# A change to a kernel

A Trainium2 kernel in raw Bass. Each change is traced through the code before it is run; then its result is given, and at the end why.

## The inputs

From the reference program:

~~~python
D_MODEL = 1024
BATCH = 1
SEQ = 256
DEPTH = 2
CHUNK = 64
N_A_LAYERS = DEPTH // 2
N_B_LAYERS = DEPTH - N_A_LAYERS
GMLP_BLOCK = 128
GMLP_WIDTH = D_MODEL
GMLP_GROUPS = 8
GMLP_GROUP_DIM = GMLP_WIDTH // GMLP_GROUPS
N_HEADS = 16
HEAD_DIM = D_MODEL // N_HEADS
LEFT_CHUNKS = 8
BAND = (LEFT_CHUNKS + 1) * CHUNK
PAD = LEFT_CHUNKS * CHUNK
REL_CLIP = 128
REL_SIZE = 2 * REL_CLIP + 1
D_FF = ((8 * D_MODEL // 3 + 127) // 128) * 128
CONV_WIDTH = 3
EPS = 1e-6
NEG_INF = -1e30
PLE_DIM = 256
SB_HEADS = 8
SB_HEAD_DIM = 64
SB_WIDTH = SB_HEADS * SB_HEAD_DIM
RW_HEADS = 8
RW_HEAD_DIM = 64
RW_WIDTH = RW_HEADS * RW_HEAD_DIM
RW_DECAY_LORA = 64
RW_AAA_LORA = 64
RW_GATE_LORA = 160
RW_GN_EPS = 64e-5
RW_IN = 3 * RW_WIDTH + RW_DECAY_LORA + RW_AAA_LORA + RW_GATE_LORA
HYB_IN = 3 * SB_WIDTH + RW_IN
HYB_OUT = SB_WIDTH + RW_WIDTH
MLA_HEADS = 16
MLA_NOPE = 64
MLA_ROPE = 32
MLA_V = 64
MLA_Q_RANK = 384
MLA_KV_RANK = 256
MLA_DOWN = MLA_Q_RANK + MLA_KV_RANK + MLA_ROPE
def setup_inputs(seed=0):
    out = dict(first_inputs(seed))
    for name, value in second_inputs(seed + 1).items():
        if name != "x":
            out[name + "_2"] = value
    return out
def setup_inputs(seed=0):
    import zlib
    import numpy as np
    out = dict(_drawn_inputs(seed))
    spreads = {}
    factors = {'a_v_norm_g': 5.007,
     'a_b_s': 7.592,
     'kv_norm_g': 8.0,
     'b_norm_g': 8.0,
     'f_conv_b': 5.26,
     'ffn_conv_b_2': 8.0,
     'ple_gate_norm_2': 5.866,
     'rw_a0_2': 4.227,
     'rw_k_k_2': 2.999,
     'rw_ln_w_2': 3.168,
     'rw_ln_b_2': 8.0,
     'mla_q_norm_2': 8.0,
     'mla_kv_norm_2': 5.198}
    for name, (base, spread) in spreads.items():
        noise = np.random.default_rng([zlib.crc32(name.encode()), seed]).standard_normal(out[name].shape)
        drawn = base * np.exp(spread * noise) if base else spread * noise
        out[name] = __import__('jax').numpy.asarray(drawn.astype(out[name].dtype))
    for name, factor in factors.items():
        out[name] = (out[name] * factor).astype(out[name].dtype)
    return out
~~~

## The kernel

This version passes the check below. Parts that the changes do not touch are left out, as marked.

~~~python
from contextlib import ExitStack
import numpy as np
import concourse.bass as bass
from concourse import mybir
F32 = mybir.dt.float32
F32R = mybir.dt.float32r
I32 = mybir.dt.int32
ALU = mybir.AluOpType
ACT = mybir.ActivationFunctionType
AX_X = mybir.AxisListType.X
P = 128
T = 256
D = 1024
KD = D // P
FF = 2816
KF = FF // P
# ... lines 17 to 28 left out
MLA_SCALE = 96 ** -0.5
DECAY = -float(np.exp(np.float64(-0.5)))
_PLAN = [("gm_u", 2), ("gm_v", 4), ("gm_w", 2), ("gm_o", 4), ("up0", 22), ("dn0", 11),
         ("at_k", 4), ("at_q", 4), ("at_v", 4), ("at_o", 4), ("up1", 22), ("dn1", 11),
         ("hy", 14), ("hy_o", 4), ("up2", 22), ("dn2", 11), ("pl_p0", 1), ("pl_g0", 4),
         ("ml_d", 3), ("ml_k", 2), ("ml_v", 1), ("ml_q", 3), ("ml_o", 4),
         ("up3", 22), ("dn3", 11), ("pl_p1", 1), ("pl_g1", 4)]
C0, NCH = {}, 0
for _name, _n in _PLAN:
    C0[_name] = NCH
    NCH += _n
_VECS = [("a_norm", 8), ("a_vnorm", 8), ("kv_norm", 8), ("b_norm", 8), ("f_norm0", 8), ("f_norm1", 8),
         ("cw0", 132), ("cw1", 132), ("cb0", 44), ("cb1", 44), ("fin1", 8),
         ("at_norm0", 8), ("at_norm1", 8), ("ff_norm0", 8), ("ff_norm1", 8),
# ... lines 43 to 46 left out
         ("eps", 1), ("gn_eps", 1), ("freq", 1), ("turn", 1), ("phase", 1), ("ln256", 1)]
VC, NV = {}, 0
for _name, _n in _VECS:
# ... lines 50 to 65 stand in the diff
BESIDE = 8
def source(c):
    if c < 2:
# ... lines 69 to 75 left out
    if c in (C0["hy"] + 9, C0["hy"] + 10):
        return 2 * C0["hy"] + 19 - c
# ... lines 78 to 84 left out
LOOPED = ((2, C0["at_q"] // RING), ((C0["at_o"] + RING - 1) // RING, (C0["hy"] + 9) // RING),
          ((C0["hy"] + 10) // RING + 1, C0["ml_d"] // RING),
# ... lines 87 to 91 left out
def build(nc, stream, x_t, vecs, wst, bsp, rel, hyc, w0, lora, mlc, pos, p_t, out):
    with ExitStack() as ctx:
        def sem(name):
            return ctx.enter_context(nc.semaphore(name))
        def sb(name, shape, dt=F32, where=ctx):
            return where.enter_context(nc.sbuf_tensor(name, shape, dt))
        raw = [sb(f"raw{i}", [P, CHUNK]) for i in range(RING)]
        w_hi = [sb(f"w_hi{i}", [P, CHUNK], F32R) for i in range(RING)]
        w_lo = [sb(f"w_lo{i}", [P, CHUNK], F32R) for i in range(RING)]
        hT = sb("hT", [P, KD, T])
# ... lines 102 to 107 stand in the diff
        xB = sb("xB", [P, KD, 2, T], F32R)
        with ExitStack() as ph:
            xt = sb("xt", [P, KD, T], where=ph)
# ... lines 111 to 117 left out
            with ExitStack() as f:
                uT = sb("uT", [P, KD, T], where=f)
                vnat = sb("vnat", [P, 2, D], where=f)
# ... lines 121 to 126 left out
            with ExitStack() as f:
                at_qT = sb("at_qT", [P, KD, T], where=f)
                at_k = sb("at_k", [P, KD, T], where=f)
                at_v = sb("at_v", [P, 2, D], where=f)
# ... lines 131 to 134 left out
            with ExitStack() as f:
# ... lines 136 to 138 left out
                ml_v = sb("ml_v", [P, 2, D], where=f)
# ... lines 140 to 148 left out
            xt_flat = xt[:].rearrange("p k t -> p (k t)")
# ... lines 150 to 159 left out
            with ExitStack() as f:
                hcon = sb("hcon", [P, HCON], where=f)
                w0_wlal = sb("w0_wlal", [P, 768], where=f)
# ... lines 163 to 168 stand in the diff
            slot += [sb(f"slot{i}", [P, RBLK, T], where=f) for i in range(12, 16)]
        w0b, wlal = w0_wlal[:, 0:512], w0_wlal[:, 512:768]
# ... lines 171 to 177 left out
        ps = ctx.enter_context(nc.psum_tensor("ps", [P, 8, 512], F32))
        eye, ones = eye_ones[:, 0:P], eye_ones[:, P:2 * P]
        def half(bank, h):
            return ps[:, bank, T * h:T * h + T]
        def col(name, j=0, n=1):
            return vec[:, VC[name] + j:VC[name] + j + n]
        def dcol(name, j, off):
            if isinstance(j, int):
                return col(name, off + j)
# ... lines 187 to 202 left out
        h_updated = sem("h_updated")
        sq_made = sem("sq_made")
        ss_summed = sem("ss_summed")
# ... lines 206 to 211 stand in the diff
        raw_hi = sem("raw_hi")
        raw_lo = sem("raw_lo")
        raw_scaled = sem("raw_scaled")
        dve_own = sem("dve_own")
        act_own = sem("act_own")
# ... lines 217 to 258 left out
        def wait_mat(eng, i, n, but=None):
            for order, s in ((BY_ACT, mat_act), (BY_DVE, mat_dve)):
                if i in order and s is not but:
                    eng.wait_ge(s, sum(EVACS.get(j, 1) * 2 for j in order[:order.index(i)]) + n)
# ... lines 263 to 266 left out
            return slot[(1, 0, 2)[i]][:, b, :]
        def hy_bank(g):
# ... lines 269 to 274 stand in the diff
            return slot[i][:].rearrange("p b t -> p (b t)")
        class Own:
            def __init__(self, eng, s):
                self.eng, self.s, self.n = eng, s, 0
            def mark(self, ins):
                ins.then_inc(self.s, 1)
                self.n += 1
                return self.n
            def wait(self, n=None):
                self.eng.wait_ge(self.s, self.n if n is None else n)
        class Chunk:
            def __init__(self, first, it=None):
                self.first, self.it, self.slot = first, it, first % RING
            def count(self, more):
                return self.first + more if self.it is None else self.it * RING + (self.first + more)
            def landed(self):
                n = 16 * (self.first // RING + 1)
                return n if self.it is None else self.it * 16 + n
            def ahead(self):
                if self.it is None and self.first + AHEAD >= NCH:
                    return None
                return Chunk(self.first + AHEAD, self.it)
# ... lines 297 to 301 left out
        def wait_up(eng, g):
            if g in ends_chunk:
                eng.wait_ge(chunk_used, ends_chunk[g] + 1)
            else:
                eng.wait_ge(up_done, g + 1 - sum(e < g for e in ends_chunk))
        @block.sync
        def _(sp):
# ... lines 309 to 312 left out
            for b in range(2):
                sp.dma_start(hT[:, 2 * b:2 * b + 2], x_t[:, 2 * b:2 * b + 2]).then_inc(x_landed[b], 16)
            sp.dma_start(*half_chunk(0, 1)).then_inc(raw_landed[0], 16)
            for b in range(2, 4):
                sp.dma_start(hT[:, 2 * b:2 * b + 2], x_t[:, 2 * b:2 * b + 2]).then_inc(x_landed[b], 16)
# ... lines 318 to 336 left out
            for b in range(4):
                sp.wait_ge(xt_made, FINAL_XT + 2 * b + 2)
                sp.dma_start(out[:, 2 * b:2 * b + 2], xt[:, 2 * b:2 * b + 2]).then_inc(stored, 16)
            sp.wait_ge(stored, 64)
        @block.gpsimd
        def _(pool):
            def add_squares(n):
                pool.wait_ge(sq_made, 4 * n + 2)
                nc.gpsimd.tensor_tensor(xt[:, 0:2, :], xt[:, 0:2, :], xt[:, 2:4, :], ALU.add).then_inc(sq_added, 1)
                if n in FOLDED:
                    pool.wait_ge(sq_made, 4 * n + 3)
                    pool.wait_ge(sq_added, ADDED_BY[n] + 1)
                    nc.gpsimd.tensor_tensor(xt[:, 0:2, :], xt[:, 0:2, :], xt[:, 4:6, :], ALU.add).then_inc(sq_added, 1)
            nc.gpsimd.memset(wsT[:, 0, :], 0.0).then_inc(cleared, 1)
            add_squares(N_GM)
            pool.wait_ge(sq_added, ADDED_BY[N_GM] + 2)
            pool.wait_ge(gm_landed, 32)
            nc.gpsimd.memset(wsT[64:128, :, 0:64], 0.0).then_inc(gm_masked, 1)
            add_squares(N_FF0)
            add_squares(N_AT)
            pool.wait_ge(h_updated, 8)
            pool.dma_start(at_bias[:], rel).then_inc(bias_landed, 16)
            pool.wait_ge(sq_added, ADDED_BY[N_AT] + 2)
# ... lines 360 to 366 stand in the diff
            add_squares(N_HY)
# ... lines 368 to 374 stand in the diff
            pool.dma_start(ml_pos[:], bass.AP(pos.tensor, 0, [[0, P], [1, T]])).then_inc(ml_landed, 16)
# ... lines 376 to 382 stand in the diff
        @block.scalar
        def _(act):
            own = Own(act, act_own)
# ... lines 386 to 391 left out
            def inverse_root(dst, sums, width, made):
                own.mark(nc.scalar.activation(dst, sums, ACT.Ln, bias=col("eps"), scale=1.0 / width))
                own.wait()
                nc.scalar.activation(dst, dst, ACT.Exp, scale=-0.5).then_inc(made, 1)
# ... lines 396 to 402 stand in the diff
                    nc.scalar.preload_act_table_set("natural_log_exp_and_others")
                act.wait_ge(h_updated, 4 * (n - 1) + b + 1)
                if n in EARLY:
                    round_early(n, b)
                nc.scalar.activation(xt[:, 2 * b:2 * b + 2, :], hT[:, 2 * b:2 * b + 2, :],
                                     ACT.Square).then_inc(sq_made, 1)
            def square_norm(n):
                for b in range(4):
                    square(n, b)
                root_norm(n)
            def root_norm(n):
                act.wait_ge(ss_summed, n + 1)
                inverse_root(rs[:], half(4, 0), D, rs_made)
            def round_unit(o, dst, u):
                lo, hi = UNITS[u]
                act.wait_ge(xt_made, 8 * o + hi)
                nc.scalar.activation(dst[:, lo:hi, 0, :], xt[:, lo:hi, :], ACT.Copy).then_inc(x_hi_made, 1)
# ... lines 420 to 422 left out
            def split_and_square(name, n):
# ... lines 424 to 429 left out
                root_norm(n)
            def ffn(f, n):
                c0, base, both = C0[f"up{f}"], PAIRS * f, f < 2
                goff = KF if both else 0
                def linear(acc, bank, q, off):
                    for b in range(2):
                        j = 2 * q + b if isinstance(q, int) else q * 2 + b
                        last = nc.scalar.activation(acc[:, b, :], half(bank, b), ACT.Identity,
                                                    bias=dcol(f"cb{f}", j, off),
                                                    scale=dcol(f"cw{f}", j, off + 2 * (goff + KF)))
# ... lines 440 to 521 left out
            def square_x(b):
                nc.scalar.activation(xt[:, 2 * b:2 * b + 2, :], hT[:, 2 * b:2 * b + 2, :], ACT.Square).then_inc(sq_made, 1)
# ... lines 524 to 533 left out
            own.wait()
# ... lines 535 to 538 left out
            own.wait()
# ... lines 540 to 558 left out
            nc.scalar.activation(vnat[:, 1, :], vnat[:, 1, :], ACT.Copy, scale=gm_rs[:, 1:2]).then_inc(gm_scaled, 1)
# ... lines 560 to 578 left out
            def qkv_copy(g):
                act.wait_ge(chunk_used, C0["at_k"] + g + 1)
                two = ps[:, g if g < 4 else g % 2, :].rearrange("p (b t) -> p b t", b=2)
                if g < 4:
                    ins = nc.scalar.activation(at_k[:, 2 * g:2 * g + 2, :], two, ACT.Copy)
                elif g < 8:
                    ins = nc.scalar.activation(at_qT[:, 2 * (g - 4):2 * (g - 4) + 2, :], two, ACT.Copy, scale=0.125)
                else:
                    ins = nc.scalar.activation(at_v[:, :, T * (g - 8):T * (g - 7)], two, ACT.Copy)
                ins.then_inc(qkv_evac, 1)
            for g in range(5):
                if g >= early:
                    split_hi(Chunk(C0["at_k"] + g).ahead())
                else:
                    act.wait_ge(raw_scaled, SCALED_AT[N_AT] + g + 1)
# ... lines 594 to 633 left out
            round_o(0, 6)
            round_o(0, 7)
# ... lines 636 to 647 stand in the diff
                if u >= 2:
                    act.wait_ge(after_made, u - 1)
                buf, z = sb_l[u % 2][:], ps[:, 4 + 2 * (u % 2):6 + 2 * (u % 2), 0:384]
                own.mark(nc.scalar.activation(buf, z, ACT.Abs))
                own.wait()
                own.mark(nc.scalar.activation(buf, buf, ACT.Exp, scale=-1.0))
                own.wait()
# ... lines 655 to 661 left out
            def decay(dst, i, sign):
                cums = ps[:, 2:6, :].rearrange("p b (t i n) -> p b t i n", t=2, i=2)
                nc.scalar.activation(slot[dst][:].rearrange("p b (t n) -> p b t n", t=2), cums[:, :, :, i, :], ACT.Exp,
                                     scale=sign).then_inc(decay_made, 1)
            def hy_copy(g):
                act.wait_ge(chunk_used, c0 + g + 1)
                if g < EARLY[N_HY][1]:
                    act.wait_ge(raw_scaled, SCALED_AT[N_HY] + g + 1)
                two = ps[:, hy_bank(g), :].rearrange("p (b t) -> p b t", b=2)
                if g < 8:
                    for b in range(2 if g < 7 else 1):
                        last = nc.scalar.activation(mixed_block(2 * g + b), half(hy_bank(g), b), ACT.Copy,
                                                    scale=om_mu[:, 2 * g + b:2 * g + b + 1])
                    last.then_inc(hy_lin, 1)
                elif g in (8, 10):
                    nc.scalar.activation(sb_q[:, g - 8:g - 6, :], two, ACT.Copy, scale=0.125).then_inc(hy_evac, 1)
# ... lines 678 to 696 left out
            nc.scalar.activation(slot[9][:], slot[8][:], ACT.Square).then_inc(kk_sq, 1)
# ... lines 698 to 710 left out
            own.wait()
            nc.scalar.activation(slot[9][:], slot[9][:], ACT.Exp, scale=-0.5, bias=col("ln256")).then_inc(kk_rn, 1)
# ... lines 713 to 766 left out
            for b in range(2):
                act.wait_ge(yc_made, b + 1)
                nc.scalar.activation(slot[13][:, 2 * b:2 * b + 2, :], slot[12][:, 2 * b:2 * b + 2, :],
                                     ACT.Square).then_inc(y_sq, 1)
            for b in range(2):
# ... lines 772 to 775 left out
                own.wait()
                nc.scalar.activation(slot[14][:, 2 * b:2 * b + 2, :], slot[14][:, 2 * b:2 * b + 2, :], ACT.Exp,
                                     scale=-0.5).then_inc(y_rstd, 1)
# ... lines 779 to 792 left out
            def ple(i):
# ... lines 794 to 797 left out
                for b in range(4):
# ... lines 799 to 802 left out
                    nc.scalar.activation(pl_sq[:, 2 * b:2 * b + 2, :], ps[:, b, :].rearrange("p (b t) -> p b t", b=2),
                                         ACT.Square).then_inc(e_evac, 1)
# ... lines 805 to 807 left out
                for g in range(4):
# ... lines 809 to 812 left out
                    if g >= 2:
                        act.wait_ge(h_updated, 4 * (n if i == 0 else n) + g - 1)
# ... lines 815 to 828 left out
            def latent(s):
                act.wait_ge(raw_scaled, SCALED_AT[N_ML] + s + 1)
# ... lines 831 to 833 left out
                nc.scalar.activation(xt[:, b:b + n, :], two, ACT.Square).then_inc(c_evac, 1)
                if s < 2:
                    nc.scalar.activation(xA[:, 3 + s, 0, :], half(s, 1 - s), ACT.Copy,
                                         scale=col("c_norm", s)).then_inc(kv_hi, 1)
# ... lines 838 to 840 left out
            def round_latent(k, nth):
                act.wait_ge(c_made, nth)
                nc.scalar.activation(xA[:, k if k < 3 else k + 2, 0, :], xt[:, k, :], ACT.Copy).then_inc(c_hi, 1)
# ... lines 844 to 847 left out
            def q_copy(m):
                wait_up(act, 12 + m)
                for i in range(2):
                    last = nc.scalar.activation(ml_q[64 * i:64 * i + 64, m, :], half(m % 2, i)[0:64], ACT.Copy,
                                                scale=-MLA_SCALE)
# ... lines 853 to 914 left out
        def _(dve):
            own = Own(dve, dve_own)
            def link(ins):
                own.mark(ins)
                own.wait()
            def split_lo(c):
                if c is None:
                    return
                dve.wait_ge(hi_made, c.count(1))
                nc.vector.tensor_tensor(w_lo[c.slot][:], raw[c.slot][:], w_hi[c.slot][:].bitcast(F32),
                                        ALU.subtract).then_inc(lo_made, 1)
            def root(n):
                dve.wait_ge(rs_made, n + 1)
            def fold_squares(n):
                dve.wait_ge(sq_made, 4 * n + 4)
                dve.wait_ge(sq_added, ADDED_BY[n] + 2)
                nc.vector.tensor_tensor(xt[:, 6:8, :], xt[:, 6:8, :], xt[:, 0:2, :], ALU.add).then_inc(sq_folded, 1)
            def refine(y, sums, width, tmp):
                link(nc.vector.tensor_tensor(tmp, y, y, ALU.mult))
                link(nc.vector.scalar_tensor_tensor(out=tmp, in0=sums, scalar=EPS * width, in1=tmp, op0=ALU.add, op1=ALU.mult))
                link(nc.vector.tensor_scalar(tmp, tmp, -0.5 / width, 1.5, ALU.mult, ALU.add))
                link(nc.vector.tensor_tensor(y, y, tmp, ALU.mult))
            def rest_x(o, dst, u):
                lo, hi = UNITS[u]
                dve.wait_ge(x_hi_made, 5 * o + u + 1)
                nc.vector.tensor_tensor(dst[:, lo:hi, 1, :], xt[:, lo:hi, :], dst[:, lo:hi, 0, :].bitcast(F32),
                                        ALU.subtract).then_inc(x_lo_made, 1)
            def rope_angles():
# ... lines 943 to 948 left out
                link(nc.vector.tensor_copy(ml_ang, ml_pos[:]))
                link(nc.vector.tensor_scalar(ml_ang, ml_ang, col("freq"), None, ALU.mult))
                link(nc.vector.tensor_scalar(ml_n, ml_ang, 1.0 / two_pi, col("turn"), ALU.mult, ALU.add))
                link(nc.vector.tensor_scalar(ml_n, ml_n, magic, None, ALU.add))
                link(nc.vector.tensor_scalar(ml_n, ml_n, magic, None, ALU.subtract))
                for c in (c1, c2, c3):
                    link(nc.vector.scalar_tensor_tensor(out=ml_ang, in0=ml_n, scalar=-c, in1=ml_ang, op0=ALU.mult, op1=ALU.add))
                link(nc.vector.tensor_scalar(ml_ang, ml_ang, col("phase"), None, ALU.add))
                lim = 3.1415925
                nc.vector.tensor_scalar(ml_ang, ml_ang, lim, -lim, ALU.min, ALU.max).then_inc(cs_arg, 1)
# ... lines 959 to 965 stand in the diff
                rest_x(o, dst, 4)
            def rest_early(n, b):
# ... lines 968 to 974 stand in the diff
            def scale_early(n, i, c, bank):
                dve.wait_ge(chunk_used, c + 1)
                two = ps[:, bank, :].rearrange("p (b t) -> p b t", b=2)
                nc.vector.tensor_tensor(two, two, rs[:].unsqueeze(1).broadcast_to([P, 2, T]),
                                        ALU.mult).then_inc(raw_scaled, 1)
            def add_quarter(b, bank):
                nc.vector.tensor_tensor(hT[:, 2 * b:2 * b + 2, :], hT[:, 2 * b:2 * b + 2, :],
                                        ps[:, bank, :].rearrange("p (b t) -> p b t", b=2),
                                        ALU.add).then_inc(h_updated, 1)
            def add_projection(name, n, banks=(4, 5, 6, 7)):
                for g in range(4):
# ... lines 986 to 988 left out
                    if g:
                        rest_early(n, g - 1)
                rest_early(n, 3)
                fold_squares(n)
                split_lo(Chunk(C0[name] + 4).ahead())
            def ffn(f, n):
# ... lines 995 to 999 left out
                def convolve(acc, bank, q, off, nth):
                    for b in range(2):
                        j = q * 2 + b
                        nc.vector.scalar_tensor_tensor(out=acc[:, b, 2:T], in0=half(bank, b)[:, 0:T - 2],
                                                       scalar=dcol(f"cw{f}", j, off), in1=acc[:, b, 2:T],
                                                       op0=ALU.mult, op1=ALU.add).then_inc(tap_done, 1)
                    for b in range(2):
                        j = q * 2 + b
                        dve.wait_ge(tap_done, q * taps + (tap0 + nth + b + 1))
                        last = nc.vector.scalar_tensor_tensor(out=acc[:, b, 1:T], in0=half(bank, b)[:, 0:T - 1],
                                                              scalar=dcol(f"cw{f}", j, off + nblk),
                                                              in1=acc[:, b, 1:T], op0=ALU.mult, op1=ALU.add)
# ... lines 1012 to 1064 left out
                for b in range(4):
# ... lines 1066 to 1070 left out
                    if n + 1 in EARLY and b:
                        rest_early(n + 1, b - 1)
                if n + 1 in EARLY:
# ... lines 1074 to 1079 stand in the diff
            def biased_max(a, m, bias, sign):
                dve.wait_ge(scored, KD * a + m + 1)
                if m >= 3:
                    dve.wait_ge(prob_turned, KD * a + m - 2)
                pr, st = probs[a][m % 3], stats[a]
                for i in range(2):
                    for t, (lo, hi) in enumerate(((0, P), (P, 384))):
                        n = 4 * m + 2 * i + t
                        last = nc.vector.tensor_tensor_reduce(pr[:, i, lo:hi], ps[:, 4 + i, lo:hi], bias(i, t), sign, 3e38,
                                                              ALU.add, ALU.min, st[:, 0, n:n + 1])
                last.then_inc(max_made, 1)
            def normalise(a, m):
                dve.wait_ge(exp_made, KD * a + m + 1)
                pr, st = probs[a][m % 3], stats[a]
                link(nc.vector.reciprocal(st[:, 2, 4 * m:4 * m + 4], st[:, 1, 4 * m:4 * m + 4]))
# ... lines 1095 to 1108 left out
            rest_early(N_GM, 0)
            rest_early(N_GM, 1)
# ... lines 1111 to 1113 left out
            rest_early(N_GM, 2)
            rest_early(N_GM, 3)
# ... lines 1116 to 1130 left out
            def v_sums(g):
                dve.wait_ge(gm_evac, g + 3)
                for t in range(2):
# ... lines 1134 to 1136 left out
                    own.wait()
# ... lines 1138 to 1141 left out
            nc.vector.tensor_reduce(gm_rs[:, 2:4], gm_sum[:].rearrange("p (t g) -> p t g", t=2), AX_X,
                                    ALU.add).then_inc(gm_sums, 1)
# ... lines 1144 to 1146 left out
            for k in range(KD):
# ... lines 1148 to 1161 left out
                nc.vector.tensor_tensor(xt[:, k, :], xt[:, k, :], uT[:, k, :], ALU.mult).then_inc(xt_made, 1)
# ... lines 1163 to 1176 left out
            scale_early(N_AT, 0, C0["at_k"], 0)
            scale_early(N_AT, 1, C0["at_k"] + 1, 1)
            split_lo(Chunk(C0["at_k"] + 1).ahead())
            scale_early(N_AT, 2, C0["at_k"] + 2, 2)
# ... lines 1181 to 1215 left out
            rest_o(0, 6)
            rest_o(0, 7)
# ... lines 1218 to 1238 stand in the diff
            tri = h_tri.unsqueeze(1).unsqueeze(1).broadcast_to([P, 2, 2, P])
            def logs(u):
# ... lines 1241 to 1244 left out
                link(nc.vector.scalar_tensor_tensor(out=sb_ls[u % 2][:], in0=z, scalar=0.0, in1=sb_l[u % 2][:],
                                                    op0=ALU.min, op1=ALU.subtract))
                link(nc.vector.tensor_tensor(sb_l[u % 2][:], sb_ls[u % 2][:], z, ALU.subtract))
                nc.vector.tensor_tensor(diagonal(sb_l[u % 2]), diagonal(sb_l[u % 2]), tri, ALU.mult).then_inc(log_made, 1)
            def add_after(u):
                dve.wait_ge(after_made, u + 1)
                nc.vector.tensor_tensor(sb_ls[u % 2][:], sb_ls[u % 2][:],
                                        ps[:, 4 + 2 * (u % 2):6 + 2 * (u % 2), 0:384], ALU.add).then_inc(arg_made, 1)
# ... lines 1253 to 1259 left out
            def shift(g):
                dve.wait_ge(hy_lin, g + 1)
                for b in range(2 if g < 7 else 1):
                    dst = mixed_block(2 * g + b)
                    last = nc.vector.scalar_tensor_tensor(out=dst[:, 1:T], in0=half(hy_bank(g), b)[:, 0:T - 1],
                                                          scalar=col("rw_mu", 2 * g + b), in1=dst[:, 1:T],
                                                          op0=ALU.mult, op1=ALU.add)
                last.then_inc(hy_mixed, 1)
            dve.wait_ge(hy_landed, 32)
            scale_early(N_HY, 0, c0, 0)
            scale_early(N_HY, 1, c0 + 1, 1)
            shift(0)
            shift(1)
            scale_early(N_HY, 2, c0 + 2, 2)
# ... lines 1274 to 1278 left out
            for b in range(RBLK):
                last = nc.vector.tensor_scalar(slot[8][:, b, :], slot[1][:, b, :], col("rw_kk", b), None, ALU.mult)
# ... lines 1281 to 1283 left out
            for t in range(2):
                dve.wait_ge(w_proj, t + 1)
                nc.vector.tensor_tensor(flat(3)[:, 512 * t:512 * t + 512], ps[:, 2 + t, :], w0b, ALU.add).then_inc(w_arg, 1)
# ... lines 1287 to 1300 left out
            own.wait()
# ... lines 1302 to 1352 left out
            def with_eye(i, dst, factor):
                for b in range(2):
                    dve.wait_ge(mat_done, 2 * i + b + 1)
                    nc.vector.scalar_tensor_tensor(out=part(dst, b), in0=halves(i, b), scalar=float(factor),
                                                   in1=wide(eye64), op0=ALU.mult, op1=ALU.add).then_inc(mat_dve, 1)
# ... lines 1358 to 1369 left out
            for b in range(2):
                nc.vector.scalar_tensor_tensor(out=part(11, b), in0=part(10, b), scalar=-1.0, in1=wide(eye64),
                                               op0=ALU.mult, op1=ALU.add).then_inc(imdt_made, 1)
# ... lines 1373 to 1378 stand in the diff
            split_lo(Chunk(c0 + 13).ahead())
            split_lo(Chunk(C0["hy_o"]).ahead())
# ... lines 1381 to 1383 left out
            for c in range(NRCH):
# ... lines 1385 to 1396 left out
                else:
                    link(nc.vector.tensor_tensor(states[c % 2], states[(c - 1) % 2], small(2), ALU.add))
# ... lines 1399 to 1403 left out
            for b in range(2):
                dve.wait_ge(y_rstd, b + 1)
                for k in (2 * b, 2 * b + 1):
                    own.mark(nc.vector.scalar_tensor_tensor(out=slot[15][:, k, :], in0=slot[12][:, k, :],
                                                            scalar=col("rw_lnw", k), in1=slot[14][:, k, :], op0=ALU.mult,
                                                            op1=ALU.mult))
                own.wait()
                for k in (2 * b, 2 * b + 1):
                    own.mark(nc.vector.scalar_tensor_tensor(out=slot[15][:, k, :], in0=slot[15][:, k, :],
                                                            scalar=col("rw_lnb", k), in1=slot[9][:, k, :], op0=ALU.add,
                                                            op1=ALU.add))
                own.wait()
# ... lines 1416 to 1422 left out
            co = C0["hy_o"]
            for g in range(4):
# ... lines 1425 to 1430 stand in the diff
            rest_early(N_FF2, 3)
            fold_squares(N_FF2)
            split_lo(Chunk(co + 3).ahead())
            root(N_FF2)
            scale_x(OUT_FF2, xB, "ff_norm0")
            ffn(2, N_FF2)
            def ple(i):
                n, o = (N_PL0, OUT_PL0) if i == 0 else (N_PL1, OUT_PL1)
                c0 = C0[f"pl_p{i}"]
                root(n)
                scale_x(o, xA, f"pl_gnorm{i}")
                for evacs, to, by in ((2, 0, 2), (4, 4, 6), (4, 4, 0)):
                    dve.wait_ge(e_evac, 4 * i + evacs)
                    if by == 0:
                        own.wait()
                    added = nc.vector.tensor_tensor(pl_sq[:, to:to + 2, :], pl_sq[:, to:to + 2, :],
                                                    pl_sq[:, by:by + 2, :], ALU.add)
                    if by:
                        own.mark(added)
# ... lines 1450 to 1452 left out
                for k in range(KD):
                    own.mark(nc.vector.scalar_tensor_tensor(out=pl_e[:, k, :], in0=half(k // 2, k % 2),
                                                            scalar=col(f"pl_norm{i}", k), in1=pl_rb[:], op0=ALU.mult,
                                                            op1=ALU.mult))
                own.wait()
                for g in range(4):
# ... lines 1459 to 1462 left out
                    link(nc.vector.tensor_tensor(pl_sg[g % 2][:], pl_sg[g % 2][:], pl_e[:, 2 * g:2 * g + 2, :], ALU.mult))
                    nc.vector.tensor_tensor(hT[:, 2 * g:2 * g + 2, :], hT[:, 2 * g:2 * g + 2, :], pl_sg[g % 2][:],
                                            ALU.add).then_inc(h_updated, 1)
                    if g == 1:
                        split_lo(Chunk(c0 + 3).ahead())
                    if n + 1 in EARLY and g:
                        rest_early(n + 1, g - 1)
                if n + 1 in EARLY:
                    rest_early(n + 1, 3)
# ... lines 1472 to 1480 left out
            def scale_latent(j, nth):
                dve.wait_ge(c_rs, nth)
                refine(ml_rs[j], half(4 + j, 0), (384, 256)[j], ml_pr[1][:, 0, 0:T])
                for k in ((0, 1, 2), (3, 4))[j]:
                    gain = col("q_norm", k) if j == 0 else col("c_norm", k - 3)
                    nc.vector.scalar_tensor_tensor(out=xt[:, k, :], in0=ml_c[:, k, :], scalar=gain, in1=ml_rs[j],
                                                   op0=ALU.mult, op1=ALU.mult).then_inc(c_made, 1)
            def rest_latent(k, nth):
                dve.wait_ge(c_hi, nth)
                x = xA[:, k if k < 3 else k + 2]
                nc.vector.tensor_tensor(x[:, 1, :], xt[:, k, :], x[:, 0, :].bitcast(F32), ALU.subtract).then_inc(c_lo, 1)
# ... lines 1492 to 1566 left out
            add_projection("ml_o", N_FF3, O_BANK)
            root(N_FF3)
            scale_x(OUT_FF3, xB, "ff_norm1")
            ffn(3, N_FF3)
            ple(1)
            root(N_FIN2)
            for k in range(KD):
                nc.vector.scalar_tensor_tensor(out=xt[:, k, :], in0=hT[:, k, :], scalar=col("fin2", k), in1=rs[:],
                                               op0=ALU.mult, op1=ALU.mult).then_inc(xt_made, 1)
        @block.tensor
        def _(pe):
# ... lines 1578 to 1585 left out
            def plain(out, lhsT, rhs, start=True, stop=True):
                return nc.tensor.matmul(out, lhsT, rhs, start=start, stop=stop, skip_group_check=True)
            def weight(c, i, n=1):
                return w_hi[c.slot][:, P * i:P * (i + n)], w_lo[c.slot][:, P * i:P * (i + n)]
# ... lines 1590 to 1616 stand in the diff
                for k in range(KD):
                    if k in between:
                        between[k]()
# ... lines 1620 to 1717 left out
            wide_chunk(in_halves[0], 0, xA, early_ready(N_GM), {4: lambda: pe.wait_ge(lo_made, 1)})
# ... lines 1719 to 1781 left out
            early_pair(N_AT, Chunk(c0), Chunk(c0 + 1), 5)
            wide_chunk(Chunk(c0 + 2), 2, early_tile(N_AT))
# ... lines 1784 to 1802 left out
                pe.wait_ge(o_lo, k + 1)
            wide_chunk(Chunk(C0["at_o"]), 4, xA, ready_o, {2: lambda: mixes(6, 7)})
# ... lines 1805 to 1812 stand in the diff
                    pe.wait_ge(decay_made, 3)
                elif u == 1:
# ... lines 1815 to 1823 left out
            def stick_after(u):
                pe.wait_ge(log_made, u + 1)
                for i in range(2):
                    bank = 4 + 2 * (u % 2) + i
                    plain(ps[:, bank, 0:384], h_after, sb_l[u % 2][:, i, :], stop=False)
                    last = plain(ps[:, bank, P:T], ones, sb_l[u % 2][:, i, T:384], start=False)
# ... lines 1830 to 1840 left out
            c0 = C0["hy"]
# ... lines 1842 to 2007 left out
            def ple(i):
# ... lines 2009 to 2021 left out
                def e_sums():
                    pe.wait_ge(e_folded, i + 1)
                    plain(half(5, 1), ones, pl_sq[:, 4, :], True, False)
                    plain(half(5, 1), ones, pl_sq[:, 5, :], False, True).then_inc(e_ss, 1)
# ... lines 2026 to 2159 left out
                        last.then_inc(chunk_used, 1)
            for g in range(2, 4):
                wide_chunk(Chunk(C0["ml_o"] + g), O_BANK[g], xB)
# ... lines 2163 to 2169 stand in the diff
def _chunks(blocks):
    return blocks.transpose(0, 2, 1, 3).reshape(-1, P, CHUNK)
# ... lines 2172 to 2174 left out
def _by_rows(w):
    n = w.shape[0] // 256
    return w.reshape(n, 2, P, D).transpose(0, 2, 1, 3).reshape(n, P, CHUNK)
# ... lines 2178 to 2183 left out
def _constants():
    i = np.arange(P)
    s = np.arange(64)
    eye, ones = np.eye(P), np.ones((P, P))
    after = (i[:, None] > i[None, :])
# ... lines 2189 to 2197 left out
    hyc = np.concatenate([eye, ones, after, tri, head, head / 64.0, cum, cum_x] + small, 1)
# ... lines 2199 to 2280 left out
~~~

## The check

Each version is built for the chip and then run in the instruction-level simulator with its race detector on. The run must end, and the outputs must be finite and agree with the reference within bounds. A version can fail by a data race, a semaphore race, a deadlock, NaN or inf, wrong values, a read of memory that it has not written, or a refusal by the build. The simulator fills memory that was never written with NaN and refuses most reads of bytes that still belong to an earlier tile. The race detector takes semaphore waits and drains, with what follows from them, as order. Queue order serves between TensorE's matmuls and transposes, except in the row-tile case below; on another engine it does not order a compute instruction's write after an earlier compute instruction's read, whatever the distance. It also counts as data races, when nothing orders them, two engines on one PSUM bank and 32-partition quadrant, reads included; two matmuls from different row tiles of one tiling mode into one bank and quadrant; and two Pool instructions in which different Q7 cores both read or both write the same 16 partitions, the cores being counted from each operand's start partition. A wait on an engine's compute instruction covers its earlier compute instructions. Most reads of SBUF or PSUM bytes last written under another tensor's name are refused, padding included.

## Change 1, to the kernel above

~~~diff
--- before.py
+++ after.py
@@ -50,16 +50,15 @@
     VC[_name] = NV
     NV += _n
 OUT_GATED, OUT_FF0, OUT_KV, OUT_Q, OUT_FF1, OUT_HY, OUT_FF2, OUT_PL0, OUT_FF3, OUT_PL1 = range(10)
-N_GM, N_FF0, N_AT, N_FF1, N_FIN1, N_HY, N_FF2, N_PL0, N_ML, N_FF3, N_PL1, N_FIN2 = range(12)
+N_GM, N_FF0, N_AT, N_FF1, N_HY, N_FF2, N_PL0, N_ML, N_FF3, N_PL1, N_FIN2 = range(11)
 EARLY = {N_GM: ("a_norm", 4), N_FF0: ("f_norm0", 2), N_AT: ("kv_norm", 3), N_FF1: ("f_norm1", 2), N_HY: ("at_norm0", 3),
          N_FF2: ("ff_norm0", 2), N_ML: ("at_norm1", 3), N_FF3: ("ff_norm1", 2)}
 EARLY_AT = {n: i for i, n in enumerate(EARLY)}
 SCALED_AT = {n: sum(c for m, (_, c) in EARLY.items() if m < n) for n in EARLY}
-FOLDED = tuple(n for n in range(12) if n not in (N_FIN1, N_FIN2))
-ADDED_BY = {n: sum(2 if m in FOLDED else 1 for m in range(n)) for n in range(12)}
+FOLDED = tuple(range(N_FIN2))
+ADDED_BY = {n: sum(2 if m in FOLDED else 1 for m in range(n)) for n in range(11)}
 FOLD_AT = {n: i for i, n in enumerate(FOLDED)}
 FINAL_XT = 8 * 10
-FILL = (3, 9)
 GATE_BANK = (4, 6, 7, 5)
 K_BANK, V_BANK, O_BANK = (0, 1, 2, 3, 7, 0, 1, 2), (3, 7, 0, 1), (0, 1, 6, 7)
 UNITS = ((0, 1), (1, 2), (2, 4), (4, 6), (6, 8))
@@ -102,6 +101,7 @@
         vec = sb("vec", [P, NV])
         eye_ones = sb("eye_ones", [P, 2 * P])
         rs = sb("rs", [P, T])
+        hy_gain = sb("hy_gain", [P, KD])
         with ExitStack() as f:
             sb("xB_early", [P, 4, 2, T], where=f)
             xB_late = sb("xB_late", [P, 4 * 2 * T], where=f)
@@ -163,6 +163,7 @@
                 gl = sb("gl", [P, 2, T], where=f)
                 pend = sb("pend", [P, RBLK, NRCH], where=f)
                 om_mu = sb("om_mu", [P, 15], where=f)
+                fin_rs = sb("fin_rs", [P, T], where=f)
                 slot = [sb(f"slot{i}", [P, RBLK, T], where=f) for i in range(12)]
         with ExitStack() as f:
             lora_w = sb("lora_w", [P, 4, 512], where=f)
@@ -206,6 +207,8 @@
         sq_added = sem("sq_added")
         sq_folded = sem("sq_folded")
         rs_made = sem("rs_made")
+        fin_sq, fin_folded, fin_made, fin_mean, fin_scaled = [
+            sem(n) for n in ("fin_sq", "fin_folded", "fin_made", "fin_mean", "fin_scaled")]
         xt_made = sem("xt_made")
         x_hi_made = sem("x_hi_made")
         x_lo_made = sem("x_lo_made")
@@ -269,6 +272,8 @@
             return g if g < 4 else g % 2
         def product_bank(i, b):
             return (2 * i + b) % 3 if i < BESIDE else 2 * ((i + 2) % 4) + b
+        def early_gain(n, k):
+            return hy_gain[:, k:k + 1] if n == N_HY else col(EARLY[n][0], k)
         def early_tile(n):
             return xB if n in (N_FF1, N_HY, N_ML) else xA
         def flat(i):
@@ -360,7 +365,6 @@
             pool.wait_ge(bias_landed, 16)
             nc.gpsimd.memset(at_bias[0:64, :, 192:256], NEG).then_inc(bias_ready, 1)
             add_squares(N_FF1)
-            add_squares(N_FIN1)
             pool.wait_ge(h_updated, 16)
             pool.dma_start(hcon[:], hyc[:, 2 * P:]).then_inc(hy_landed, 16)
             pool.dma_start(w0b, bass.AP(w0.tensor, 0, [[0, P], [1, 512]])).then_inc(hy_landed, 16)
@@ -368,7 +372,7 @@
             pool.wait_ge(x_lo_made, 5 * (OUT_HY + 1))
             pool.dma_start(lora_w[:], lora).then_inc(lora_landed, 16)
             add_squares(N_FF2)
-            pool.wait_ge(h_updated, 24)
+            pool.wait_ge(h_updated, 20)
             pool.dma_start(pl_in[:], p_t[0]).then_inc(p_landed, 16)
             pool.wait_ge(hid_lo, 3 * PAIRS)
             pool.dma_start(ml_con[:], mlc).then_inc(ml_landed, 16)
@@ -376,7 +380,7 @@
             add_squares(N_PL0)
             add_squares(N_ML)
             add_squares(N_FF3)
-            pool.wait_ge(h_updated, 36)
+            pool.wait_ge(h_updated, 32)
             pool.dma_start(pl_in[:], p_t[1]).then_inc(p_landed, 16)
             add_squares(N_PL1)
             add_squares(N_FIN2)
@@ -396,7 +400,7 @@
             def round_early(n, b):
                 for k in (2 * b, 2 * b + 1):
                     last = nc.scalar.activation(early_tile(n)[:, k, 0, :], hT[:, k, :], ACT.Copy,
-                                                scale=col(EARLY[n][0], k))
+                                                scale=early_gain(n, k))
                 last.then_inc(raw_hi, 1)
             def square(n, b, preload=True):
                 if b == 0 and preload:
@@ -636,12 +640,17 @@
             split_and_square("at_o", N_FF1)
             round_x(OUT_FF1, xA)
             ffn(1, N_FF1)
-            square_norm(N_FIN1)
             c0 = C0["hy"]
             for b in range(4):
                 square(N_HY, b)
+                for k in (2 * b, 2 * b + 1):
+                    last = nc.scalar.activation(slot[2 + k // 4][:, k % 4, :], hT[:, k, :], ACT.Square, scale=col("fin1", k))
+                last.then_inc(fin_sq, 1)
             split_hi(Chunk(c0).ahead())
-            root_norm(N_HY)
+            act.wait_ge(ss_summed, N_HY + 1)
+            inverse_root(fin_rs[:], half(4, 0), D, fin_made)
+            act.wait_ge(fin_mean, 1)
+            inverse_root(rs[:], rs[:], 1, rs_made)
             round_x(OUT_HY, xA)
             def log_parts(u):
                 act.wait_ge(z_made, u + 1)
@@ -959,7 +968,8 @@
             rest_after = {2: 0, 3: 1, 5: 2, 7: 3}
             def scale_x(o, dst, gain):
                 for k in range(KD):
-                    nc.vector.scalar_tensor_tensor(out=xt[:, k, :], in0=hT[:, k, :], scalar=col(gain, k), in1=rs[:],
+                    nc.vector.scalar_tensor_tensor(out=xt[:, k, :], in0=hT[:, k, :],
+                                                   scalar=early_gain(N_HY, k) if o == OUT_HY else col(gain, k), in1=rs[:],
                                                    op0=ALU.mult, op1=ALU.mult).then_inc(xt_made, 1)
                     if k in rest_after:
                         rest_x(o, dst, rest_after[k])
@@ -968,7 +978,7 @@
                 dve.wait_ge(raw_hi, 4 * EARLY_AT[n] + b + 1)
                 for k in (2 * b, 2 * b + 1):
                     last = nc.vector.scalar_tensor_tensor(out=early_tile(n)[:, k, 1, :], in0=hT[:, k, :],
-                                                          scalar=col(EARLY[n][0], k),
+                                                          scalar=early_gain(n, k),
                                                           in1=early_tile(n)[:, k, 0, :].bitcast(F32), op0=ALU.mult,
                                                           op1=ALU.subtract)
                 last.then_inc(raw_lo, 1)
@@ -1074,6 +1084,13 @@
                     rest_early(n + 1, 3)
                 if n + 1 in FOLDED:
                     fold_squares(n + 1)
+                if n + 1 == N_HY:
+                    dve.wait_ge(fin_sq, 4)
+                    for i in (2, 3):
+                        own.mark(nc.vector.tensor_tensor(slot[i][:, 0:2, :], slot[i][:, 0:2, :], slot[i][:, 2:4, :], ALU.add))
+                    own.wait()
+                    nc.vector.tensor_tensor(slot[2][:, 0:2, :], slot[2][:, 0:2, :], slot[3][:, 0:2, :],
+                                            ALU.add).then_inc(fin_folded, 1)
                 split_lo(Chunk(d0 + PAIRS - 1).ahead())
                 if n + 1 == N_AT:
                     split_lo(Chunk(C0["at_k"]).ahead())
@@ -1218,21 +1235,17 @@
             add_projection("at_o", N_FF1)
             root(N_FF1)
             scale_x(OUT_FF1, xA, "f_norm1")
+            link(nc.vector.tensor_tensor(hy_gain[:], col("fin1", 0, KD), col("at_norm0", 0, KD), ALU.mult))
             ffn(1, N_FF1)
-            root(N_FIN1)
-            for k in range(KD):
-                ins = nc.vector.scalar_tensor_tensor(out=hT[:, k, :], in0=hT[:, k, :], scalar=col("fin1", k), in1=rs[:],
-                                                     op0=ALU.mult, op1=ALU.mult)
-                if k % 2:
-                    ins.then_inc(h_updated, 1)
+            c0 = C0["hy"]
+            dve.wait_ge(fin_made, 1)
+            link(nc.vector.scalar_tensor_tensor(out=rs[:], in0=half(4, 1), scalar=1.0 / D, in1=fin_rs[:], op0=ALU.mult,
+                                                op1=ALU.mult))
+            nc.vector.tensor_tensor(rs[:], rs[:], fin_rs[:], ALU.mult).then_inc(fin_mean, 1)
+            split_lo(Chunk(c0).ahead())
             nc.vector.tensor_scalar(om_mu[:], col("rw_mu", 0, 15), -1.0, 1.0, ALU.mult, ALU.add).then_inc(mu_ready, 1)
-            dve.wait_ge(h_updated, 20)
-            for b in range(4):
-                rest_early(N_HY, b)
-            fold_squares(N_HY)
-            c0 = C0["hy"]
-            split_lo(Chunk(c0).ahead())
             root(N_HY)
+            link(nc.vector.tensor_tensor(rs[:], rs[:], fin_rs[:], ALU.mult))
             scale_x(OUT_HY, xA, "at_norm0")
             def diagonal(tile):
                 return tile[:].rearrange("p h (b q) -> p h b q", b=3)[:, :, 0:3:2, :]
@@ -1373,6 +1386,9 @@
             with_eye(8, 2, 1)
             with_eye(10, 7, 1)
             split_lo(Chunk(c0 + 12).ahead())
+            for k in range(KD):
+                nc.vector.scalar_tensor_tensor(out=hT[:, k, :], in0=hT[:, k, :], scalar=col("fin1", k), in1=fin_rs[:],
+                                               op0=ALU.mult, op1=ALU.mult).then_inc(fin_scaled, 1)
             with_eye(14, 7, -1)
             with_eye(16, 15, 1)
             with_eye(18, 4, 1)
@@ -1425,6 +1441,8 @@
                 if g == 1 or g == 2:
                     split_lo(Chunk(co + g).ahead())
                 dve.wait_ge(chunk_used, co + g + 1)
+                if g == 0:
+                    dve.wait_ge(fin_scaled, KD)
                 add_quarter(g, 4 + g)
                 if g:
                     rest_early(N_FF2, g - 1)
@@ -1590,27 +1608,28 @@
             def keep_clock(n, bank=6):
                 for _ in range(n):
                     plain(ps[:, bank, 0:P], ones, ones)
-            def sum_quarters(n, quarters, idle=True):
+            def sum_quarters(n, quarters):
                 for b in quarters:
                     if b == 1:
                         continue
                     if b == 0:
                         pe.wait_ge(sq_added, ADDED_BY[n] + 1)
                     else:
-                        if b == 3 and idle:
-                            keep_clock(FILL[0])
                         pe.wait_ge(sq_made, 4 * n + b + 1)
                     for k in (2 * b, 2 * b + 1):
                         last = plain(half(4, 0), ones, xt[:, k, :], k == 0, k == KD - 1)
                 if b == 3:
                     last.then_inc(ss_summed, 1)
-                    if idle:
-                        keep_clock(FILL[1])
             in_halves = Chunk(0), Chunk(1)
             def sum_folded(n):
                 pe.wait_ge(sq_folded, FOLD_AT[n] + 1)
                 plain(half(4, 0), ones, xt[:, 6, :], True, False)
-                plain(half(4, 0), ones, xt[:, 7, :], False, True).then_inc(ss_summed, 1)
+                last = plain(half(4, 0), ones, xt[:, 7, :], False, True)
+                if n == N_HY:
+                    pe.wait_ge(fin_folded, 1)
+                    plain(half(4, 1), ones, slot[2][:, 0, :], False, False)
+                    last = plain(half(4, 1), ones, slot[2][:, 1, :], False, True)
+                last.then_inc(ss_summed, 1)
             def wide_chunk(c, bank, x, ready=None, between={}, blocks=2):
                 if c not in in_halves:
                     pe.wait_ge(lo_made, c.count(1))
@@ -1805,8 +1824,6 @@
             for g in range(1, 4):
                 wide_chunk(Chunk(C0["at_o"] + g), 4 + g, xA)
             ffn(1, N_FF1, OUT_FF1, xA)
-            keep_clock(10, 3)
-            sum_quarters(N_FIN1, range(4))
             def stick_scores(u):
                 pe.wait_ge(hy_evac, 2 if u < 2 else 4)
                 if u == 0:
@@ -2163,7 +2180,7 @@
             ffn(3, N_FF3, OUT_FF3)
             ple(1)
             keep_clock(12)
-            sum_quarters(N_FIN2, (2, 3), idle=False)
+            sum_quarters(N_FIN2, (2, 3))
 def _cols(v):
     v = np.asarray(v).reshape(-1)
     return v.reshape(-1, P).T
~~~

### Trace

1. The hunks in order.
 - Constants: `N_FIN1` goes, 11 norms remain, `FOLDED` = 0..9, `FILL` goes.
 - New SBUF: `hy_gain` [P,8] (32 B) and `fin_rs` [P,256] (1 KiB, before the slots).
 - New semaphores: `fin_sq, fin_folded, fin_made, fin_mean, fin_scaled`.
 - `early_gain`: picks `hy_gain` for N_HY.
 - Pool: one `add_squares` goes; `h_updated` thresholds 24 and 36 become 20 and 32.
 - ACT: gain-weighted squares into slots 2 and 3, then two inverse roots.
 - DVE: `scale_x` and `rest_early` take the new gain, the `ffn` tail folds the slots, `rs` is combined, and hT is scaled later, after `with_eye(10, 7, 1)`.
 - PE: the idle matmuls go, `sum_folded` gains `half(4, 1)`, and the N_FIN1 sum goes.

2. Does the algebra hold? Formerly h' = h·fin1·r1, then h'·at_norm0·r2. Now `Square` with `scale=col("fin1", k)` gives (fin1·h)², and its sum over D times `fin_rs` twice is mean(h'²). `inverse_root(rs[:], rs[:], 1, rs_made)` gives r2 with the same eps, and DVE makes `rs` = r2·r1. `hy_gain` = fin1·at_norm0 is used in `round_early`, `rest_early` and `scale_x(OUT_HY)`. The product is the same, and the residual hT gets fin1·r1 before `add_quarter`.

3. Counts. Increments of `h_updated`: gm_o 4, dn0 8, at_o 12, dn1 16, hy_o 20, dn2 24, ple0 28, ml_o 32, dn3 36, ple1 40. `square(n, b)` waits for `4 * (n - 1) + b + 1`. For N_HY=4 that is 13..16, for N_FF2=5 it is 17..20, and for N_FIN2=10 it is 37..40. Pool's 20 and 32 are hy_o and ml_o, the events meant before. ple's `4*n + g - 1` with N_PL0=6 and g=2 gives 25, the first ple update. `rs_made` gets one increment per norm, the fifth being N_HY; `ss_summed` likewise. These close.

4. Is N_HY's fold entered? In `ffn(1, N_FF1)`, n+1 = 4 is in EARLY and FOLDED, so `rest_early` for b=0..3 and `fold_squares(4)` run there, and the old calls after it are removed. Pool's `add_squares(N_HY)` follows `wait_ge(h_updated, 16)`, which DVE satisfies before it folds. No cycle appears.

5. `hy_gain`: its first writer is the `link(...)` before `ffn(1, N_FF1)`. ACT first reads it after `h_updated` >= 13, a later DVE increment, and that wait covers the earlier DVE instruction. DVE reads it after its own wait. Closed.

6. Slots 2 and 3: for b=0..3, k=0..7 fills blocks 0..3 of slot 2, then of slot 3. DVE waits `fin_sq` >= 4, adds halves, `own.wait()`, then adds slot 3 into slot 2 and raises `fin_folded`. PE waits for it and reads blocks 0 and 1. All bytes are written under these names first. Later rewrites (slot 2 through `mixed_block`, slot 3 through `flat(3)`) come after ACT's `ss_summed` wait or after DVE waits that descend from it.

7. Could ACT's slot 2 write, allowed from `h_updated` = 13, overtake PE still reading dn1's hidden blocks in the same bytes? The attention tiles under that region are finished by `h_updated` = 12, and gating scratch is finished before dn1's sums. Where the hidden tile lies, and whether the last dn1 chunk signals per quarter, is left out. No printed line shows an overlap; this remains the open risk.

8. xB is now written early at the tail of ffn(1). That FFN's input is xA (`scale_x(OUT_FF1, xA, ...)`), and xB's last printed use is as early tile of N_FF1, whose up chunks precede dn1. `h_updated` = 13 descends from PE work after those reads. The early products go to banks 0, 1 and 2, as for N_AT after ffn(0), gated by `raw_hi` and, for those that read the low parts, by `raw_lo`, which DVE raises for b=0 only after adding quarter 1.

9. PSUM: `half(4, 1)` is opened with `start=False`. The preceding `plain(half(4, 0), ones, xt[:, 6, :], True, False)` clears the bits of the whole bank; the Trainium skill's PSUM page says a `first_mm` clears the 2 KiB bank on the quadrants written. So the first matmul on columns 256..511 overwrites and the second adds. The increment is on the last matmul, and TensorE matmuls complete in order. `half(4, 0)` is not cleared again.

10. Bank 4 readers: ACT's `Ln` reads `half(4, 0)` after `ss_summed`; DVE reads `half(4, 1)` after `fin_made`, raised by the Exp that follows that `Ln`. They do not overlap. PE next uses bank 4 only after its first chunk on xA, which waits for ACT's `round_x(OUT_HY, xA)`, hence after `xt_made` and after the DVE read.

11. `rs`: DVE overwrites it after its own reads in scale_x(OUT_FF1). The `fin_made` wait descends from a later DVE fold, so those reads are covered. Then come link, `fin_mean`, ACT's Ln and Exp with `own.wait()`, `rs_made`, and a linked DVE product before `scale_x`. Ordered throughout. The DVE operation with `half(4, 1)` has one PSUM tensor input and an SBUF output: legal.

12. Late hT scaling: the eight in-place writes follow ACT's reads (`raw_hi` and `fin_sq` were waited on) and DVE's own reads in `scale_x`, covered by `rest_x(o, dst, 4)` waiting on an ACT round that waited for `xt_made` of all eight. `add_quarter(0)` waits for `fin_scaled` >= 8, and ACT reads hT next at 17. `fin_rs` has no other writer. Closed.

13. Does moving `split_lo(Chunk(c0).ahead())` behind `fin_made` deadlock? PE must reach `sum_folded(N_HY)` without that chunk. ACT's `split_hi` precedes its `ss_summed` wait, so only PE's order matters. The call is in left-out lines, as is AHEAD; nothing printed places a chunk needing that split before the sum.

14. `sum_quarters` loses `idle`; the printed caller is changed, and any other caller is left out. The new tensors take 1 KiB + 32 B; the total cannot be formed. The removed pool and PE waits on N_FIN1 have no printed dependant: pool's `h_updated` 16 remains ahead of the hcon DMA.

15. No printed line yields a failure. The riskiest new access is the early write of slots 2 and 3 (a race if bytes are shared with hidden blocks that PE may still be reading), then the moved split. Consumption of the slots is closed by `pe.wait_ge(fin_folded, 1)`. The forecast is a pass, with a data race as the main alternative.

Verdict before the run: it passes the check (chance of passing: 69 in 100).

### Result

The version passed the check.

## Why change 1 passed

A near version failed with a data race:

~~~text
PsumBankConflict: PSUM bank conflict (core 0): PE WRITE(ps) and the earlier Activation READ(ps) both use PSUM bank 4, partitions 0-31, and nothing orders them: the earlier instruction is Activation instruction #414 and engine PE is only synchronized with Activation instructions through #412.
Prior Instruction I-1371 : ACT Activation wait:S[ss_summed]>=5 out=[dt.float32@fin_rs_set:[[256, 128], [1, 256]]] in=[dt.float32@ps_set+2048:[[4096, 128], [1, 256]], dt.float32@vec_set+700:[[706, 128], [1, 1]], 0.0009765625, 0] func=ActivationFunctionType.Ln  update:S[act_own]++1
[cut]
~~~

From that version to this one:

~~~diff
--- before.py
+++ after.py
@@ -208,6 +208,6 @@
         sq_folded = sem("sq_folded")
         rs_made = sem("rs_made")
-        fin_sq, fin_folded, fin_summed, fin_made, fin_mean, fin_scaled = [
-            sem(n) for n in ("fin_sq", "fin_folded", "fin_summed", "fin_made", "fin_mean", "fin_scaled")]
+        fin_sq, fin_folded, fin_made, fin_mean, fin_scaled = [
+            sem(n) for n in ("fin_sq", "fin_folded", "fin_made", "fin_mean", "fin_scaled")]
         xt_made = sem("xt_made")
         x_hi_made = sem("x_hi_made")
@@ -1239,7 +1239,5 @@
             ffn(1, N_FF1)
             c0 = C0["hy"]
-            dve.wait_ge(ss_summed, N_HY + 1)
             dve.wait_ge(fin_made, 1)
-            dve.wait_ge(fin_summed, 1)
             link(nc.vector.scalar_tensor_tensor(out=rs[:], in0=half(4, 1), scalar=1.0 / D, in1=fin_rs[:], op0=ALU.mult,
                                                 op1=ALU.mult))
@@ -1627,9 +1625,10 @@
                 pe.wait_ge(sq_folded, FOLD_AT[n] + 1)
                 plain(half(4, 0), ones, xt[:, 6, :], True, False)
-                plain(half(4, 0), ones, xt[:, 7, :], False, True).then_inc(ss_summed, 1)
+                last = plain(half(4, 0), ones, xt[:, 7, :], False, True)
                 if n == N_HY:
                     pe.wait_ge(fin_folded, 1)
                     plain(half(4, 1), ones, slot[2][:, 0, :], False, False)
-                    plain(half(4, 1), ones, slot[2][:, 1, :], False, True).then_inc(fin_summed, 1)
+                    last = plain(half(4, 1), ones, slot[2][:, 1, :], False, True)
+                last.then_inc(ss_summed, 1)
             def wide_chunk(c, bank, x, ready=None, between={}, blocks=2):
                 if c not in in_halves:
~~~

The place most easily broken was PSUM bank 4, which now holds two sums: `half(4, 0)` for the plain squares and `half(4, 1)` for the gain-weighted ones. ACT's `Ln` reads `half(4, 0)` after `act.wait_ge(ss_summed, N_HY + 1)`. In the passing version `sum_folded` raises `ss_summed` once, on `last`, which for N_HY is the second `half(4, 1)` matmul. Every PE write of these two sums to bank 4 therefore precedes the `Ln`. DVE reads `half(4, 1)` only after `fin_made`, raised by the Exp behind that `Ln`.

The near version put `.then_inc(ss_summed, 1)` on the second `half(4, 0)` matmul and issued the two `half(4, 1)` matmuls afterwards under `fin_summed`. The message shows the result: Activation #414, with `wait:S[ss_summed]>=5`, writing `fin_rs` and reading `ps_set+2048` (4 × 512, bank 4), against a PE write to bank 4, with PE synchronized only through Activation #412. PE's `fin_folded` wait descends from the squares that ACT issued before the `Ln`, so it cannot cover the `Ln`.

The deciding rule is that two engines may not touch one bank and 32-partition quadrant unordered, even at disjoint columns. The Trainium skill's PSUM page and the message agree on it.

On a chip. No chip run of this version is shown, and a pass in the simulator leaves that open.

The trace in hindsight. The forecast was right. Steps 9 and 10 decided it: "The increment is on the last matmul", followed by the `Ln` after `ss_summed` and DVE after `fin_made`. Together they order every bank 4 access that the near version raced, although step 15 ranked the slot 2 and 3 writes as the riskiest access. Recounted: N_HY = 4 makes the wait 5, as in the message; N_FIN2 = 10 gives 37 to 40. Steps 7, 13 and 14, and the order of early products in step 8, rested partly on left-out lines. The pass settles step 7's overlap doubt and step 13's deadlock doubt in the simulator only.

To carry over. When a second accumulation is added to a PSUM bank that another engine reads, check that the semaphore releasing that reader is raised by the last matmul into the bank, not by the last one of the reader's own columns, or that PE waits for that reader before its later matmuls into the bank.
